# A change to a kernel

A Trainium2 kernel in raw Bass. Each change is traced through the code before it is run; then its result is given, and at the end why.

## The inputs

From the reference program:

~~~python
D_MODEL = 1024
BATCH = 1
SEQ = 512
DEPTH = 2
CHUNK = 64
N_MIXERS = 4
HEAD_DIM = 64
ROT_DIM = HEAD_DIM // 4
ROPE_THETA = 500000.0
NORM_EPS = 1e-6
QBLK = 128
NEG_INF = -1e30
A_HEADS = D_MODEL // HEAD_DIM
A_KV_HEADS = 4
WINDOW = 128
WIN_CHUNKS = WINDOW // CHUNK
B_HEADS = D_MODEL // (2 * HEAD_DIM)
C_HEADS = D_MODEL // HEAD_DIM
C_LOOKBACK = 8
MAX_REL = 256
D_HEADS = D_MODEL // HEAD_DIM
D_KV_HEADS = 4
IDX_HEADS = 8
IDX_DIM = 64
TOPK_MAX = 256
D_FF = 2816
CONV_W = 3
A_IN = (A_HEADS + 2 * A_KV_HEADS) * HEAD_DIM
B_IN = 3 * B_HEADS * 2 * HEAD_DIM
C_IN = 3 * C_HEADS * HEAD_DIM
D_IN = (D_HEADS + 2 * D_KV_HEADS) * HEAD_DIM + IDX_HEADS * IDX_DIM + IDX_DIM + IDX_HEADS
kernel_name = 'hybrid_chunk_causal_interleaved_trunk'
_drawn_inputs = setup_inputs
def setup_inputs(seed: int = 0) -> dict:
    key = jax.random.key(seed)
    ks = iter(jax.random.split(key, 32))
    f32 = jnp.float32
    def w(shape, fan_in):
        return jax.random.normal(next(ks), shape, f32) * fan_in ** -0.5
    def gain(shape):
        return 1.0 + 0.02 * jax.random.normal(next(ks), shape, f32)
    def small(shape, sc):
        return sc * jax.random.normal(next(ks), shape, f32)
    na, nb, nc, nd = (_n_layers_of(i) for i in range(N_MIXERS))
    x = jax.random.normal(next(ks), (BATCH, SEQ, D_MODEL), f32)
    offset = jax.random.randint(next(ks), (BATCH, 1), 0, 4096, dtype=jnp.int32)
    positions = (offset + jnp.arange(SEQ, dtype=jnp.int32)[None, :]).astype(jnp.int32)
    return {
        'x': x,
        'positions': positions,
        'attn_norm': gain((DEPTH, D_MODEL)),
        'ffn_norm': gain((DEPTH, D_MODEL)),
        'ffn_w_up': w((DEPTH, D_MODEL, 2 * D_FF), D_MODEL),
        'ffn_conv_w': w((DEPTH, CONV_W, D_FF), CONV_W),
        'ffn_conv_b': small((DEPTH, D_FF), 0.02),
        'ffn_w_down': w((DEPTH, D_FF, D_MODEL), D_FF),
        'a_w_in': w((na, D_MODEL, A_IN), D_MODEL),
        'a_sinks': small((na, A_HEADS), 0.5),
        'a_w_out': w((na, A_HEADS * HEAD_DIM, D_MODEL), A_HEADS * HEAD_DIM),
        'b_w_in': w((nb, D_MODEL, B_IN), D_MODEL),
        'b_lam_q1': small((nb, HEAD_DIM), 0.1),
        'b_lam_k1': small((nb, HEAD_DIM), 0.1),
        'b_lam_q2': small((nb, HEAD_DIM), 0.1),
        'b_lam_k2': small((nb, HEAD_DIM), 0.1),
        'b_subln': gain((nb, 2 * HEAD_DIM)),
        'b_w_out': w((nb, B_HEADS * 2 * HEAD_DIM, D_MODEL), B_HEADS * 2 * HEAD_DIM),
        'c_w_in': w((nc, D_MODEL, C_IN), D_MODEL),
        'c_rel_bias': small((nc, C_HEADS, 2 * MAX_REL + 1), 0.1),
        'c_w_out': w((nc, C_HEADS * HEAD_DIM, D_MODEL), C_HEADS * HEAD_DIM),
        'd_w_in': w((nd, D_MODEL, D_IN), D_MODEL),
        'd_idx_knorm': gain((nd, IDX_DIM)),
        'd_w_out': w((nd, D_HEADS * HEAD_DIM, D_MODEL), D_HEADS * HEAD_DIM),
        'final_norm': gain((D_MODEL,)),
    }
def setup_inputs(seed=0):
    import zlib
    import numpy as np
    out = dict(_drawn_inputs(seed))
    spreads = {}
    factors = {'attn_norm': 2.726,
     'ffn_conv_b': 3.625,
     'a_sinks': 64.0,
     'b_lam_q2': 190.151,
     'b_subln': 49.122,
     'final_norm': 23.215}
    for name, (base, spread) in spreads.items():
        noise = np.random.default_rng([zlib.crc32(name.encode()), seed]).standard_normal(out[name].shape)
        drawn = base * np.exp(spread * noise) if base else spread * noise
        out[name] = __import__('jax').numpy.asarray(drawn.astype(out[name].dtype))
    for name, factor in factors.items():
        out[name] = (out[name] * factor).astype(out[name].dtype)
    return out
~~~

## The kernel

This version passes the check below. Parts that the changes do not touch are left out, as marked.

~~~python
from contextlib import ExitStack
from itertools import chain
import math
import concourse.bass as bass
from concourse import mybir
P = 128
T = 512
NT = T // P
D = 1024
KC = D // P
HD = 64
UW = 384
F = 2816
FB = F // P
# ... lines 15 to 17 left out
SCALE = HD ** -0.5
# ... lines 19 to 24 left out
UA, UB = 4, 8
FIRST_BACK = 3
OUT_BLOCKS = ((3, 3), (0, 3), (6, 2))
OUT_SLOT = (0, 1, 1)
OB = len(OUT_BLOCKS)
# ... lines 30 to 35 stand in the diff
        ("attnB", UB, KC * UW, 3, 4), ("outB", OB, None, 1, 4),
# ... lines 37 to 48 stand in the diff
F32 = mybir.dt.float32
F32R = mybir.dt.float32r
BF16 = mybir.dt.bfloat16
I32 = mybir.dt.int32
class Chain:
    def __init__(self, eng, sem):
        self.eng, self.sem, self.base, self.k = eng, sem, 0, 0
    def link(self, ins):
        ins.then_inc(self.sem, 1)
        self.k += 1
        self.eng.wait_ge(self.sem, self.base + self.k)
# ... lines 60 to 62 left out
    def enter(self, r, per, at=0):
        self.start, self.per = self.base + self.k - per * at, per
        self.base, self.k = r * per + self.start, 0
    def leave(self, turns):
        assert self.k == self.per, (self.k, self.per)
        self.base, self.k = self.start + self.per * turns, 0
def trunk(nc, x, positions, attn_norm, ffn_norm, ffn_w_up, ffn_conv_w, ffn_conv_b, ffn_w_down,
# ... lines 70 to 72 left out
    with ctx:
        def sb(name, shape, dt=F32, stack=ctx):
            return stack.enter_context(nc.sbuf_tensor(name, shape, dt))
        def sem(name):
            return ctx.enter_context(nc.semaphore(name))
# ... lines 78 to 84 stand in the diff
        with ExitStack() as st:
            h_hi = sb("h_hi", [P, KC, T], F32R, st)
        x_rows = sb("x_rows", [P, KC, T])
        h_lo = sb("h_lo", [P, KC, T], F32R)
        w_hi = sb("w_hi", [P, 2, KC * UW], F32R)
# ... lines 90 to 95 stand in the diff
        vecs = sb("vecs", [P, 240])
        vecT = vecs[:, 0:2 * R_ALL].rearrange("p (l r) -> p l r", l=2)
# ... lines 98 to 129 left out
        with ExitStack() as st:
            u_all = sb("u_all", [P, FB, T], F32, st)
# ... lines 132 to 143 stand in the diff
            vrow = sb("vrow", [P, 2, P], F32, st)
            pos_i = sb("pos_i", [NT, P], I32, st)
# ... lines 146 to 150 left out
            turns = sb("turns", [P, NT, HALF], F32, st)
            angneg = sb("angneg", [P, NT, HALF], F32, st)
# ... lines 153 to 158 stand in the diff
        LAST_MS = 4
        SQUARES_AT = (0, 3)
# ... lines 161 to 170 left out
        raw_landed = [sem("raw_landed0"), sem("raw_landed1")]
        hi_done = sem("hi_done")
        lo_done = sem("lo_done")
# ... lines 174 to 195 left out
        sslo_done = sem("sslo_done")
# ... lines 197 to 219 left out
        olo_done = sem("olo_done")
# ... lines 221 to 228 left out
        up_done = sem("up_done")
        conv_done = sem("conv_done")
        silu_done = sem("silu_done")
        u_done = sem("u_done")
        uhi_done = sem("uhi_done")
        ulo_done = sem("ulo_done")
# ... lines 235 to 240 stand in the diff
        y_ln = sem("y_ln")
        y_root = sem("y_root")
# ... lines 243 to 252 left out
        def first_x(kc, t=None):
# ... lines 254 to 287 left out
        def shifted(kept, tensor, u, half):
            rows = slice(half * HD, (half + 1) * HD)
# ... lines 290 to 293 left out
        block = ctx.enter_context(nc.Block())
        def first(ph):
            return PHASES[ph][0]
# ... lines 297 to 302 stand in the diff
        def out_block(dc):
            for b, (dc0, n) in enumerate(OUT_BLOCKS):
# ... lines 305 to 310 left out
        def part_done(ph, i, c=None):
            n = parts(ph)
            return i * n + (PHASES[ph][6] + (n if c is None else c + 1))
# ... lines 314 to 317 left out
        def in_turn(ph):
            return (1, 0) if ph == "down0" else range(parts(ph))
# ... lines 320 to 326 left out
        LAST = {"A": UA - 1, "B": UB - 1}
        def fill_no(kind, u, c):
# ... lines 329 to 336 stand in the diff
                eng.wait_ge(proj_done, i * NT + (NT * (UNIT0[ph[4]] + 1)))
# ... lines 338 to 344 stand in the diff
                eng.wait_ge(down_used, i + ((FB - 1) * l + 1))
        @block.sync
        def _(sp):
            xv = x.rearrange("b (t p) d -> p (b t) d", p=P)
            for t in range(2):
                sp.dma_start(x_tok[:, t, 0:T], xv[:, t, 0:T]).then_inc(x_first[t], 16)
            def load_attn(ph, s, i, chunks, signal):
                w, qw, kvw = (a_w_in, 256, 64) if ph == "attnA" else (b_w_in, P, P)
                wv = w[0].rearrange("(k p) n -> p k n", p=P)
                rv = raw[:, s, :].rearrange("p (k n) -> p k n", k=KC)
                sp.dma_start(rv[:, chunks, 0:qw], wv[:, chunks, bass.ds(i * qw, qw)]).then_inc(signal, 16)
                for side in range(2):
                    at = qw + side * kvw
                    sp.dma_start(rv[:, chunks, at:at + kvw],
                                 wv[:, chunks, bass.ds(i * kvw + (D if side == 0 else v_at(ph)), kvw)])\
                      .then_inc(signal, 16)
            def load(ph, s, turn, wait):
# ... lines 362 to 367 stand in the diff
                if ph[:4] == "attn":
                    load_attn(ph, s, i, slice(0, KC), raw_landed[s])
                elif ph[:3] == "out":
                    w = a_w_out if ph == "outA" else b_w_out
                    wv = w[0].rearrange("(k p) n -> p k n", p=P)
                    dc0, n = OUT_BLOCKS[s + turn]
                    rv = raw[:, s, 0:cols(ph, s + turn)].rearrange("p (k n) -> p k n", k=KC)
                    sp.dma_start(rv, wv[:, :, bass.ds(dc0 * P, n * P)])\
                      .then_inc(raw_landed[s], 16)
                elif ph[:2] == "up":
                    wv = ffn_w_up[int(ph[2])].rearrange("(k p) n -> p k n", p=P)
                    rv = raw[:, s, 0:cols(ph)].rearrange("p (k g n) -> p k g n", k=KC, g=2)
                    for g in range(2):
                        sp.dma_start(rv[:, :, g, :], wv[:, :, bass.ds(i * P + g * F, P)])\
                          .then_inc(raw_landed[s], 16)
                else:
# ... lines 384 to 389 stand in the diff
                n = CONVW * FB
                sp.dma_start(vrow[R_CONVW:R_CONVW + n, l, :],
# ... lines 392 to 408 left out
            sp.dma_start(vrow[R_SUBLN:R_SUBLN + 1, 1, :], b_subln).then_inc(vec_landed, 16)
            sp.dma_start(sink_in[:, :], a_sinks.partition_broadcast(P)).then_inc(sink_landed, 16)
            for i, v in enumerate((b_lam_q1, b_lam_k1, b_lam_q2, b_lam_k2)):
                sp.dma_start(lam[:, i, :], v.partition_broadcast(P)).then_inc(lam_landed, 16)
            for ph in ORDER:
# ... lines 414 to 426 stand in the diff
                            load(ph, s, r, "own")
            ov = out.rearrange("b (t p) d -> p (b t) d", p=P)
            half = D // 2
# ... lines 430 to 438 left out
        def _(pool):
# ... lines 440 to 445 left out
            pool.memset(ones_d, 1.0 / D).then_inc(const_done, 1)
            pool.memset(eps[:, :], EPS).then_inc(const_done, 1)
            pool.wait_ge(const_done, CONSTS)
# ... lines 449 to 454 stand in the diff
                pe.matmul(out_, a_lo, b_hi, start=start, stop=False)
                pe.matmul(out_, a_hi, b_lo, start=False, stop=False)
                return pe.matmul(out_, a_hi, b_hi, start=False, stop=stop)
# ... lines 458 to 856 left out
            def out_projection(l):
                pe.wait_ge(olo_done, NT * UA + UB * l)
                ph = ("outA", "outB")[l]
                for dc in range(KC):
# ... lines 861 to 863 left out
                    for c in range(parts(ph)):
                        n = KC // parts(ph)
                        rows = range(max(ahead, c * n), (c + 1) * n)
                        if rows:
                            pe.wait_ge(lo_done, part_done(ph, out_block(dc)[0], c))
                            out_products(l, dc, rows)
            ahead_b = stream_b()
            start_unit0("A")
            for u in range(UA - 2):
# ... lines 873 to 879 stand in the diff
                    if not is_first:
                        pe.wait_ge(u_done, r * 2 + (FB * l + s - 1))
                    wh = w_hi[:, s, 0:cols(ph)].rearrange("p (k g n) -> p k g n", k=KC, g=2)
                    wl = w_lo[:, s, 0:cols(ph)].rearrange("p (k g n) -> p k g n", k=KC, g=2)
# ... lines 884 to 890 stand in the diff
                            pe.wait_ge(hlo_done, KC * norm + kc + 1)
                        if is_first and s == 1 and g == 0 and kc == SQUARES_AT[l]:
                            mean_square(norm)
# ... lines 894 to 907 stand in the diff
                begun = set()
                for s, bank in order:
                    dc = turned(bank)
                    part = dc * parts(ph) // KC
                    if (s, part) not in begun:
                        pe.wait_ge(lo_done, part_done(ph, r * 2 + s, turn_of(ph, r * 2 + s, part)))
# ... lines 914 to 921 stand in the diff
                                stop=(is_last and s == 1))
                    if is_last and s == 1:
# ... lines 924 to 931 left out
            def down_tok_pair(r, is_first, is_last):
                ph = "down1"
                if is_first:
                    order = [(0, 2), (0, 3), (0, 0), (0, 1)] + [(1, t) for t in range(NT)]
                elif is_last:
                    order = [(0, 0), (0, 1), (1, 0), (0, 2), (1, 1), (1, 2)]
                else:
                    order = [(s, t) for s in range(2) for t in range(NT)]
                order = [(s, t, h) for s, t in order for h in range(2)]
# ... lines 941 to 946 stand in the diff
                for s, t, h in order:
                    if (s, h) not in begun:
                        pe.wait_ge(lo_done, part_done(ph, r * 2 + s, h))
# ... lines 950 to 957 stand in the diff
                                w_hi[:, s, c], w_lo[:, s, c],
                                start=(is_first and s == 0 and t < TURNED), stop=(is_last and s == 1))
                    if is_last and s == 1:
                        ins.then_inc(down_done, 1)
                    elif (s, t, h) == [x for x in order if x[0] == s][-1]:
# ... lines 963 to 970 stand in the diff
                        down_pair(l, r, False, False)
# ... lines 972 to 987 left out
        def _(act):
            def high(ph, s, turn, used=None, c=0, wait=None):
                if c >= parts(ph):
                    return
                n = cols(ph, s + turn if ph[:3] == "out" else 0) // parts(ph)
                at = slice(c * n, (c + 1) * n)
                first = c == (1 if ph == "down0" else 0)
                if used is not None and first:
                    wait_used(act, *used)
                if first if wait is None else wait:
                    act.wait_ge(raw_landed[s], landed(ph, s, turn) if isinstance(turn, int)
                                else turn * (16 * PHASES[ph][3]) + landed(ph, s, 0))
                act.activation(w_hi[:, s, at], raw[:, s, at], ACT.Copy).then_inc(hi_done, 1)
# ... lines 1001 to 1008 left out
            def high_whole(ph, b):
                for c in in_turn(following(ph, b)):
                    high_after(ph, b, c)
# ... lines 1012 to 1233 left out
            def after_out(l):
# ... lines 1235 to 1243 left out
                high_after(ph, 2)
                act.wait_ge(ss_done, KC * norm)
# ... lines 1246 to 1271 stand in the diff
                    for s in range(2):
                        wait_used(act, down, r * 2 + s)
# ... lines 1274 to 1405 left out
        def _(dve):
            own = Chain(dve, dve_self)
            def low_w(ph, s, i, c=0):
                if c >= parts(ph):
                    return
                n = cols(ph, i if ph[:3] == "out" else 0) // parts(ph)
                at = slice(c * n, (c + 1) * n)
                dve.wait_ge(hi_done, part_done(ph, i, turn_of(ph, i, c)))
                dve.tensor_tensor(w_lo[:, s, at], raw[:, s, at], w_hi[:, s, at].bitcast(F32),
                                  ALU.subtract).then_inc(lo_done, 1)
# ... lines 1416 to 1422 left out
            def low_whole(ph, b):
                for c in in_turn(following(ph, b)):
                    low_after(ph, b, c)
# ... lines 1426 to 1462 left out
            def low_qk(kind, u, c):
                dve.wait_ge(thi_done, fill_no(kind, u, c))
                src = ps[:, qk_bank(kind, u, c), :]
                if kind == "A" and c == 2:
                    for e in range(2):
                        rows = slice(e * HD, (e + 1) * HD)
                        ins = dve.tensor_tensor(keys_by_parity(kz_lo[rows, e, :]), src[rows, :]
# ... lines 1470 to 1473 left out
                elif kind == "A":
                    ins = dve.tensor_tensor(head_queries(qt_lo)[:, :, c, :], src.rearrange("p (g q) -> p g q", g=2 * NT),
# ... lines 1476 to 1613 left out
            def low_out_a(u, t):
                dve.wait_ge(ohi_done, NT * u + t + 1)
                for e in range(2):
                    dst, src = outputs_a(ot_lo, u, t, e)
                    ins = dve.tensor_tensor(dst, src, outputs_a(ot_hi, u, t, e)[0].bitcast(F32),
# ... lines 1619 to 1753 left out
            def low_u(l, s, f):
                dve.wait_ge(uhi_done, f + (FB * l + 1))
                dve.tensor_tensor(u_lo[:, s, :], u_all[:, bass.ds(f, 1), :].rearrange("p a b -> p (a b)"),
                                  u_hi[:, s, :].bitcast(F32), ALU.subtract).then_inc(ulo_done, 1)
            def gate(l, s, f):
# ... lines 1759 to 1765 stand in the diff
                                                  in1=c[:, 1:], op0=ALU.mult, op1=ALU.add))
                dve.scalar_tensor_tensor(out=c[:, 2:], in0=a[:, 0:T - 2], scalar=w(R_CONVW),
                                         in1=c[:, 2:], op0=ALU.mult, op1=ALU.add).then_inc(conv_done, 1)
                dve.wait_ge(conv_done, f + (FB * l + 1))
                own.link(dve.tensor_tensor(a, ps[:, 2 * s + 1, :], rstd[:, :], ALU.mult))
                dve.wait_ge(silu_done, f + (FB * l + 1))
                dve.tensor_tensor(u_all[:, bass.ds(f, 1), :].rearrange("p a b -> p (a b)"), gated[:, s, :],
                                  a, ALU.mult).then_inc(u_done, 1)
            def turn_x(n):
                for k in range(2 * n, 2 * n + 2):
# ... lines 1776 to 1799 stand in the diff
                        for c in in_turn(down):
                            low_w(down, s, r * 2 + (s + 2), c)
# ... lines 1802 to 1965 left out
~~~

## The check

Each version is built for the chip and then run in the instruction-level simulator with its race detector on. The run must end, and the outputs must be finite and agree with the reference within bounds. A version can fail by a data race, a semaphore race, a deadlock, NaN or inf, wrong values, a read of memory that it has not written, or a refusal by the build. The simulator fills memory that was never written with NaN and refuses most reads of bytes that still belong to an earlier tile.

## Change 1, to the kernel above

~~~diff
--- before.py
+++ after.py
@@ -30,6 +30,7 @@
 PHASES = {}
 _first = _parts = 0
 _landed = (0, 0)
+PLAIN = (14, 6)
 for _name, _n, _cols, _dmas, _cut in (
         ("attnA", UA, KC * UW, 3, 4), ("outA", OB, None, 1, 4),
         ("up0", FB, KC * 2 * P, 2, 1), ("down0", FB, D, 1, 2),
@@ -37,12 +38,20 @@
         ("up1", FB, KC * 2 * P, 2, 1), ("down1", FB, D, 1, 2)):
     PHASES[_name] = (_first, _n, _cols, _dmas, _landed, _cut, _parts)
     _first += _n
-    _landed = tuple(_landed[_s] + 16 * _dmas * ((_n + _s) // 2) for _s in range(2))
-    _parts += _cut * _n
+    _plain = PLAIN[int(_name[2])] if _name[:2] == "up" else _n
+    _landed = tuple(_landed[_s] + 16 * _dmas * ((_plain + _s) // 2) + 48 * ((_n - _plain) // 2) for _s in range(2))
+    _parts += _cut * _plain
 ORDER = list(PHASES)
 R_CONVW, R_CONVB, R_ATTN, R_FFN, R_SUBLN, R_ALL = 0, 66, 88, 96, 104, 105
 CONSTS = 1 + HALF + 2
 TURNED = 2
+HK = KC // 2
+HT = T // 2
+QC = HK * P
+HALF_D = D // 2
+OPERANDS = ("B11", "B21", "B22", "T3", "T2", "T1", "T4")
+NEGATED = ("T1", "T2")
+SUM_COLS = 1024
 ALU = mybir.AluOpType
 ACT = mybir.ActivationFunctionType
 AX = mybir.AxisListType
@@ -78,7 +87,6 @@
         ident = sb("ident", [P, P])
         ones_r = sb("ones_r", [P, P], F32R)
         ones_d = ones_r[:, :].bitcast(F32)
-        spare = sb("spare", [P, 3 * P], BF16)
         nb = sb("nb", [P, NT, 4])
         sd = sb("sd", [P, NT, 4])
         y_ss, y_bias, y_rstd = nb[:, :, 0:2], sd[:, 0, :], sd[:, 1, :]
@@ -90,6 +98,8 @@
         w_lo = sb("w_lo", [P, 2, KC * UW], F32R)
         xT = sb("xT", [P, KC, T])
         raw = sb("raw", [P, 2, KC * UW])
+        with ExitStack() as st:
+            b21_ops = sb("b21_ops", [P, 2, 2 * T], F32R, st)
         htmp = sb("htmp", [P, 2, T])
         sq = sb("sq", [P, 2, T])
         rstd = sb("rstd", [P, T])
@@ -132,12 +142,20 @@
             u_align = sb("u_align", [P, 64], F32, st)
             u_hi = sb("u_hi", [P, 2, T], F32R, st)
             u_lo = sb("u_lo", [P, 2, T], F32R, st)
+            with ExitStack() as st_n:
+                conv_first = sb("conv_first", [P, T], F32, st_n)
+                s4_hi = sb("s4_hi", [P, QC], F32R, st_n)
+                gated_first = sb("gated_first", [P, T], F32, st_n)
+                s4_lo = sb("s4_lo", [P, QC], F32R, st_n)
             conv = sb("conv", [P, 2, T], F32, st)
             gated = sb("gated", [P, 2, T], F32, st)
             normed = sb("normed", [P, 2, T], F32, st)
-            ssacc = sb("ssacc", [P, T], F32, st)
-            ss_hi = sb("ss_hi", [P, T], F32R, st)
-            ss_lo = sb("ss_lo", [P, T], F32R, st)
+            with ExitStack() as st_n:
+                ssacc = sb("ssacc", [P, T], F32, st_n)
+                ss_hi = sb("ss_hi", [P, T], F32R, st_n)
+                ss_lo = sb("ss_lo", [P, T], F32R, st_n)
+            b22_ops = sb("b22_ops", [P, 2, HK * HT], F32R, st)
+            s4_raw = sb("s4_raw", [P, QC], F32, st)
         with ExitStack() as st:
             x_tok = sb("x_tok", [P, NT, D], F32, st)
             grow = sb("grow", [KC, P], F32, st)
@@ -153,6 +171,28 @@
             lam = sb("lam", [P, 4, HD], F32, st)
             sink_in = sb("sink_in", [P, UA * 4], F32, st)
             angcos = sb("angcos", [P, NT, HALF], F32, st)
+        w_sums = [nc.dram_tensor(f"w_sums{l}", (4 * HALF_D, (FB - PLAIN[l]) * P), F32) for l in range(2)]
+        def quarter(ap):
+            return ap.rearrange("p (k t) -> p k t", k=HK)
+        def pair_of(tensor, n):
+            return tensor[:, 2 * n:2 * n + 2, :].rearrange("p k t -> p (k t)")
+        op_hi = {"B11": pair_of(u_hi, 0), "B21": b21_ops[:, 0, :], "B22": b22_ops[:, 0, :]}
+        op_lo = {"B11": pair_of(u_lo, 0), "B21": b21_ops[:, 1, :], "B22": b22_ops[:, 1, :]}
+        for n, o in enumerate(OPERANDS[3:]):
+            op_hi[o], op_lo[o] = pair_of(h_hi, n), pair_of(h_lo, n)
+        op_hi = {o: quarter(a) for o, a in op_hi.items()}
+        op_lo = {o: quarter(a) for o, a in op_lo.items()}
+        hn = u_all[:, FB - KC:FB, :]
+        def hn_block(i, j):
+            return hn[:, i * HK:(i + 1) * HK, j * HT:(j + 1) * HT]
+        SOURCE = {"B11": (0, 0), "B12": (0, 1), "B21": (1, 0), "B22": (1, 1),
+                  "T1": (0, 0), "T3": (0, 1), "T2": (1, 1), "T4": (1, 0)}
+        def op_source(o):
+            return hn_block(*SOURCE[o])
+        def halves(ap):
+            return ap.rearrange("p (h t) -> p h t", h=2)
+        normed_parts = normed[:, :, :].rearrange("p a (h t) -> p (a h) t", h=2)
+        m1_kept, u2_kept = normed_parts[:, 2, :], normed_parts[:, 3, :]
         ps = ctx.enter_context(nc.psum_tensor("ps", [P, 8, T], F32))
         PJ, TB, OBK = (0, 1), 6, 7
         OUT_BANKS = (3, 2, 5, 0, 1, TB, 4, OBK)
@@ -235,6 +275,23 @@
         down_used = sem("down_used")
         down_done = sem("down_done")
         x_turned = sem("x_turned")
+        sum_landed = sem("sum_landed")
+        s4_landed = sem("s4_landed")
+        hn_done = sem("hn_done")
+        t_sum = sem("t_sum")
+        h_left = sem("h_left")
+        ophi_done = sem("ophi_done")
+        oplo_done = sem("oplo_done")
+        whi_done = sem("whi_done")
+        wlo_done = sem("wlo_done")
+        s4hi_done = sem("s4hi_done")
+        s4lo_done = sem("s4lo_done")
+        first_bank = sem("first_bank")
+        products_done = sem("products_done")
+        m1_out = sem("m1_out")
+        c22_done = sem("c22_done")
+        c12_done = sem("c12_done")
+        c0_done = sem("c0_done")
         x_added = sem("x_added")
         y_sq = sem("y_sq")
         y_based = sem("y_based")
@@ -297,6 +354,9 @@
         def n_blocks(ph):
             return PHASES[ph][1]
         def landed(ph, s, turn):
+            if ph[:2] == "up" and turn >= PLAIN[int(ph[2])] // 2:
+                plain = PLAIN[int(ph[2])] // 2
+                return PHASES[ph][4][s] + 32 * plain + 48 * (turn - plain + 1)
             return PHASES[ph][4][s] + 16 * PHASES[ph][3] * (turn + 1)
         def cols(ph, i=0):
             return KC * P * OUT_BLOCKS[i][1] if ph[:3] == "out" else PHASES[ph][2]
@@ -329,8 +389,17 @@
             return u * QFILLS[kind] + (FILL0[kind] + c + 1)
         def tile_no(kind, u, t):
             return u * NT + (NT * UNIT0[kind] + t + 1)
+        def nth(l, f):
+            return f + ((FB - PLAIN[0] if l else 0) - PLAIN[l] + 1)
+        def is_block(f, *blocks):
+            return isinstance(f, int) and f in blocks
+        def classical(l, f):
+            return f + (PLAIN[0] * l + 1)
         def layer(ph):
             return 0 if first(ph) < first("attnB") else 1
+        def sums_in(l):
+            blocks = [HALF_D // P * (FB - PLAIN[m]) * P // SUM_COLS for m in range(l + 1)]
+            return sum(blocks) * 8 * 16
         def wait_used(eng, ph, i):
             l = layer(ph)
             if ph[:4] == "attn":
@@ -338,7 +407,7 @@
             elif ph[:3] == "out":
                 eng.wait_ge(oproj_done, KC * l + sum(OUT_BLOCKS[i]))
             elif ph[:2] == "up":
-                eng.wait_ge(up_done, i + (FB * l + 1))
+                eng.wait_ge(up_done, classical(l, i))
             elif isinstance(i, int) and i == FB - 1:
                 eng.wait_ge(down_done, KC * (l + 1))
             else:
@@ -362,6 +431,8 @@
                 i = 2 * turn + s
                 if wait == "own":
                     sp.wait_ge(lo_done, part_done(ph, 1 if ph[:3] == "out" else i - 2))
+                elif wait == "before" and ph[:4] == "down":
+                    sp.wait_ge(wlo_done, 2 * nth(layer(ph), FB - 2 + s))
                 elif wait == "before":
                     q = ORDER[ORDER.index(ph) - 1]
                     sp.wait_ge(lo_done, part_done(q, n_blocks(q) - 2 + s))
@@ -384,6 +455,34 @@
                     wv = ffn_w_down[int(ph[4])].rearrange("(f p) n -> p f n", p=P)
                     sp.dma_start(raw[:, s, 0:D], wv[:, bass.ds(i, 1), :])\
                       .then_inc(raw_landed[s], 16)
+            def load_fourth(l, f):
+                if not is_block(f, PLAIN[l]):
+                    sp.wait_ge(s4lo_done, nth(l, f) - 1)
+                elif l:
+                    sp.wait_ge(s4lo_done, FB - PLAIN[0])
+                if is_block(f, PLAIN[l]):
+                    sp.wait_ge(sslo_done, l + 1)
+                sv = w_sums[l].rearrange("(q k p) n -> p (q k) n", p=P, k=HK)
+                at = f * P - PLAIN[l] * P
+                sp.dma_start(s4_raw[:, :].rearrange("p (k n) -> p k n", k=HK),
+                             sv[:, 3 * HK:4 * HK, bass.ds(at, P)]).then_inc(s4_landed, 16)
+            def load_seven(l, s, f):
+                if is_block(f, PLAIN[l], PLAIN[l] + 1):
+                    sp.wait_ge(lo_done, part_done(f"up{l}", f - 2))
+                    sp.wait_ge(sum_landed, sums_in(l))
+                else:
+                    sp.wait_ge(wlo_done, nth(l, f) * 2 - 4)
+                wv = ffn_w_up[l].rearrange("(k p) n -> p k n", p=P)
+                sv = w_sums[l].rearrange("(q k p) n -> p (q k) n", p=P, k=HK)
+                rv = raw[:, s, :].rearrange("p (k n) -> p k n", n=P)
+                sp.dma_start(rv[:, 0:HK, :], wv[:, HK:KC, bass.ds(f * P + F, P)]).then_inc(raw_landed[s], 16)
+                sp.dma_start(rv[:, HK:HK + KC, :], wv[:, :, bass.ds(f * P, P)]).then_inc(raw_landed[s], 16)
+                sp.dma_start(rv[:, HK + KC:, :], sv[:, 0:3 * HK, bass.ds(f * P - PLAIN[l] * P, P)])\
+                  .then_inc(raw_landed[s], 16)
+                if is_block(f, PLAIN[l]):
+                    load_fourth(l, f)
+                elif not is_block(f, PLAIN[l] + 1):
+                    load_fourth(l, f - 1)
             def v_at(ph):
                 return D + 256 if ph == "attnA" else 2 * D
             def vectors(l):
@@ -414,13 +513,24 @@
                 for s in range(2):
                     if ph != ORDER[0]:
                         load(ph, s, 0, "before")
-                if ph == "up1":
-                    sp.wait_ge(olo_done, NT * UA + UB)
+                if ph == "down1":
+                    sp.wait_ge(products_done, nth(1, FB - 1))
                     sp.dma_start(gain_end.rearrange("p a b -> p (a b)"), final_norm.partition_broadcast(P))\
                       .then_inc(gain_end_landed, 16)
                 if n_blocks(ph) <= 4:
                     for s in range(2) if ph[:3] != "out" else (1,):
                         load(ph, s, 1, "own")
+                elif ph[:2] == "up":
+                    l = layer(ph)
+                    with sp.Fori(1, PLAIN[l] // 2) as r:
+                        for s in range(2):
+                            load(ph, s, r, "own")
+                    for s in range(2):
+                        load_seven(l, s, PLAIN[l] + s)
+                    with sp.Fori(PLAIN[l] // 2 + 1, FB // 2) as r:
+                        for s in range(2):
+                            load_seven(l, s, r * 2 + s)
+                    load_fourth(l, FB - 1)
                 else:
                     with sp.Fori(1, n_blocks(ph) // 2) as r:
                         for s in range(2):
@@ -449,6 +559,30 @@
             for tensor in (kz_hi, kz_lo):
                 for e in range(2):
                     pool.memset(tensor[(1 - e) * HD:(2 - e) * HD, e, :].bitcast(F32), 0.0).then_inc(kz_done, 1)
+            def weight_sums(l, rows, c, done):
+                wv, sums = ffn_w_up[l], w_sums[l]
+                a, gate = PLAIN[l] * P + c, PLAIN[l] * P + c + F
+                def part(half, at):
+                    return wv[half * HALF_D + rows:half * HALF_D + rows + P, at:at + SUM_COLS]
+                s1, s3, s2, s4 = (sums[q * HALF_D + rows:q * HALF_D + rows + P, c:c + SUM_COLS] for q in range(4))
+                pool.dma_start(s1, part(1, gate)).then_inc(sum_landed, 16)
+                pool.dma_start(s3, part(0, a)).then_inc(sum_landed, 16)
+                pool.dma_start(s2, part(0, a)).then_inc(sum_landed, 16)
+                pool.dma_start(s4, part(1, a)).then_inc(sum_landed, 16)
+                pool.wait_ge(sum_landed, done + 4 * 16)
+                pool.dma_start(s1, part(0, gate), accum_op=ALU.add, max_dma_last_dim=4 * SUM_COLS).then_inc(sum_landed, 16)
+                pool.dma_start(s3, part(0, gate), accum_op=ALU.add, max_dma_last_dim=4 * SUM_COLS).then_inc(sum_landed, 16)
+                pool.wait_ge(sum_landed, done + 6 * 16)
+                pool.dma_start(s2, s1, accum_op=ALU.add, max_dma_last_dim=4 * SUM_COLS).then_inc(sum_landed, 16)
+                pool.wait_ge(sum_landed, done + 7 * 16)
+                pool.dma_start(s4, s2, accum_op=ALU.add, max_dma_last_dim=4 * SUM_COLS).then_inc(sum_landed, 16)
+                pool.wait_ge(sum_landed, done + 8 * 16)
+            done = 0
+            for l in range(2):
+                for c in range(0, (FB - PLAIN[l]) * P, SUM_COLS):
+                    for rows in range(0, HALF_D, P):
+                        weight_sums(l, rows, c, done)
+                        done += 8 * 16
         @block.tensor
         def _(pe):
             def hi_lo(out_, a_hi, a_lo, b_hi, b_lo, start, stop):
@@ -873,7 +1007,7 @@
                 unit_a(u)
             unit_a_before_last(UA - 2)
             unit_a_last(UA - 1)
-            def up_pair(l, r, is_first):
+            def up_pair(l, r, is_first, is_last=False):
                 ph, norm = f"up{l}", NORM["F0"] if l == 0 else NORM["F1"]
                 for s in range(2):
                     pe.wait_ge(lo_done, part_done(ph, r * 2 + s))
@@ -884,7 +1018,7 @@
                     if is_first:
                         pe.wait_ge(x_ready, KC * norm + 5)
                     order = [(g, kc) for g in range(2) for kc in range(KC)]
-                    if is_first and s == 0:
+                    if (is_first and s == 0) or (is_last and s == 1):
                         order.sort(key=lambda x: x[1])
                     for g, kc in order:
                         if is_first and s == 0 and g == 0:
@@ -894,14 +1028,41 @@
                         ins = hi_lo(ps[:, 2 * s + g, :], wh[:, kc, g, :], wl[:, kc, g, :],
                                     h_hi[:, kc, :], h_lo[:, kc, :], start=(kc == 0),
                                     stop=(kc == KC - 1))
+                        if is_last and s == 1 and g == 1 and kc in (1, 3, 5):
+                            ins.then_inc(h_left, 1)
                     ins.then_inc(up_done, 1)
+            def product(l, f, bank, half, w_high, w_low, o):
+                if is_block(f, PLAIN[l]):
+                    pe.wait_ge(oplo_done, len(OPERANDS) * l + OPERANDS.index(o) + 1)
+                out_ = ps[:, bank, half * HT:(half + 1) * HT]
+                for kc in range(HK):
+                    c = slice(kc * P, (kc + 1) * P)
+                    ins = hi_lo(out_, w_high[:, c], w_low[:, c], op_hi[o][:, kc, :], op_lo[o][:, kc, :],
+                                start=(kc == 0), stop=(kc == HK - 1))
+                return ins
+            def seven_products(l, s, f):
+                pe.wait_ge(wlo_done, nth(l, f) * 2)
+                if is_block(f, PLAIN[l] + 1):
+                    pe.wait_ge(u_done, FB * l + PLAIN[l])
+                elif not is_block(f, PLAIN[l]):
+                    pe.wait_ge(c12_done, nth(l, f) - 2)
+                at = 4 - 4 * s
+                def part(n):
+                    return w_hi[:, s, n * QC:(n + 1) * QC], w_lo[:, s, n * QC:(n + 1) * QC]
+                product(l, f, at, 0, *part(1), "B11")
+                product(l, f, at, 1, *part(4), "T3").then_inc(first_bank, 1)
+                product(l, f, at + 1, 0, *part(2), "B21")
+                product(l, f, at + 1, 1, *part(5), "T2")
+                product(l, f, at + 2, 1, *part(3), "T1")
+                product(l, f, at + 2, 0, *part(0), "T4")
+                pe.wait_ge(s4lo_done, nth(l, f))
+                product(l, f, at + 3, 0, s4_hi[:, :], s4_lo[:, :], "B22").then_inc(products_done, 1)
             def down_pair(l, r, is_first, is_last):
                 ph = f"down{l}"
                 order = [(s, dc) for s in range(2) for dc in range(KC)]
                 if is_first:
                     h = KC // 2
-                    order = [(0, dc) for dc in [*range(h, KC), 0, 1]] + [(1, dc) for dc in range(h, KC)] + \
-                            [(0, 2), (0, 3)] + [(1, dc) for dc in range(h)]
+                    order = [(s, dc) for s in range(2) for dc in [*range(h, KC), *range(h)]]
                 if is_last:
                     h = KC // 2
                     order = order[:h] + [(1 - k, dc + h * k) for dc in range(h) for k in range(2)] + order[-h:]
@@ -914,8 +1075,8 @@
                         if not begun & {(s, 0), (s, 1)}:
                             pe.wait_ge(ulo_done, r * 2 + (FB * l + s + 1))
                         begun.add((s, part))
-                    if is_first and s == 0 and bank in (0, 2):
-                        pe.wait_ge(u_done, FB * (l + 1) - (1 if bank == 0 else 0))
+                    if is_first and s == 0 and bank in (0, KC // 2):
+                        pe.wait_ge(c12_done, nth(l, FB - 1 if bank == 0 else FB - 2))
                     c = slice(dc * P, (dc + 1) * P)
                     ins = hi_lo(ps[:, bank, :], w_hi[:, s, c], w_lo[:, s, c],
                                 u_hi[:, s, :], u_lo[:, s, :], start=(is_first and s == 0),
@@ -941,6 +1102,7 @@
                 if is_last:
                     order += [(s, NT - 1, h) for h in range(2) for s in range(2)]
                 if is_first:
+                    pe.wait_ge(c12_done, nth(1, FB - 2))
                     seed(2)
                     seed(3)
                 begun = set()
@@ -950,8 +1112,8 @@
                         if not begun & {(s, 0), (s, 1)}:
                             pe.wait_ge(ulo_done, r * 2 + (FB + s + 1))
                         begun.add((s, h))
-                    if is_first and s == 0 and t < 2 and h == 0:
-                        pe.wait_ge(u_done, 2 * FB - 1 + t)
+                    if is_first and s == 0 and t == 0 and h == 0:
+                        pe.wait_ge(c12_done, nth(1, FB - 1))
                     tok = slice(t * P, (t + 1) * P)
                     c = slice(h * T, (h + 1) * T)
                     ins = hi_lo(ps[:, 2 * t + h, :], u_hi[:, s, tok], u_lo[:, s, tok],
@@ -963,8 +1125,14 @@
                         ins.then_inc(down_used, 1)
             def feed_forward(l):
                 up_pair(l, 0, True)
-                with pe.Fori(1, FB // 2) as r:
+                with pe.Fori(1, PLAIN[l] // 2 - 1) as r:
                     up_pair(l, r, False)
+                up_pair(l, PLAIN[l] // 2 - 1, False, True)
+                for s in range(2):
+                    seven_products(l, s, PLAIN[l] + s)
+                with pe.Fori(PLAIN[l] // 2 + 1, FB // 2) as r:
+                    for s in range(2):
+                        seven_products(l, s, r * 2 + s)
                 if l == 0:
                     down_pair(l, 0, True, False)
                     with pe.Fori(1, FB // 2 - 1) as r:
@@ -1246,26 +1414,111 @@
                 act.activation(ss_hi[:, :], ssacc[:, :], ACT.Copy).then_inc(sshi_done, 1)
                 rsqrt(norm, rstd[:, :], ps[:, TB, :])
             def high_u(l, s, f):
+                if is_block(f, 0):
+                    act.wait_ge(first_bank, nth(l, FB - 1))
                 act.wait_ge(u_done, f + (FB * l + 1))
                 act.activation(u_hi[:, s, :], u_all[:, bass.ds(f, 1), :], ACT.Copy).then_inc(uhi_done, 1)
             def silu(l, s, f):
                 act.wait_ge(conv_done, f + (FB * l + 1))
                 act.activation(gated[:, s, :], conv[:, s, :], ACT.Silu).then_inc(silu_done, 1)
+            def op_high(l, o):
+                if o[0] == "T":
+                    act.wait_ge(t_sum, 4 * l + 4)
+                    n = ("T3", "T2", "T1", "T4").index(o)
+                    if n == 3:
+                        act.wait_ge(up_done, classical(l, PLAIN[l] - 1))
+                    else:
+                        act.wait_ge(h_left, 3 * l + n + 1)
+                else:
+                    act.wait_ge(hn_done, KC * (l + 1))
+                act.activation(op_hi[o], op_source(o), ACT.Copy, scale=-1.0 if o in NEGATED else 1.0)\
+                   .then_inc(ophi_done, 1)
+            def seven_high(l, s, f):
+                if is_block(f, PLAIN[l], PLAIN[l] + 1):
+                    act.wait_ge(up_done, classical(l, f - 2))
+                    act.wait_ge(raw_landed[s], landed(f"up{l}", s, (f - s) // 2))
+                else:
+                    act.wait_ge(products_done, nth(l, f) - 2)
+                    act.wait_ge(raw_landed[s], landed(f"up{l}", s, (f - s) // 2) if isinstance(f, int)
+                                else f * 24 + (landed(f"up{l}", s, PLAIN[l] // 2) - 24 * (PLAIN[l] + s)))
+                act.activation(w_hi[:, s, :], raw[:, s, :], ACT.Copy).then_inc(whi_done, 1)
+            def fourth_high(l, f):
+                act.wait_ge(s4_landed, nth(l, f) * 16)
+                if is_block(f, PLAIN[l]):
+                    act.wait_ge(u_done, FB * l + PLAIN[l])
+                else:
+                    act.wait_ge(products_done, nth(l, f) - 1)
+                act.activation(s4_hi[:, :], s4_raw[:, :], ACT.Copy).then_inc(s4hi_done, 1)
+            def m1_from(l, s, f):
+                act.wait_ge(first_bank, nth(l, f))
+                if is_block(f, PLAIN[l]):
+                    act.wait_ge(u_done, FB * l + PLAIN[l])
+                else:
+                    act.wait_ge(c12_done, nth(l, f) - 1)
+                act.activation(m1_kept, ps[:, 4 - 4 * s, 0:HT], ACT.Copy).then_inc(m1_out, 1)
+            def first_tap(l, f):
+                act.wait_ge(c12_done, nth(l, f))
+                act.wait_ge(u_done, f + FB * l)
+                act.activation(conv[:, 0, :], normed[:, 0, :], ACT.Identity,
+                               bias=vecT[:, l, bass.ds(f + R_CONVB, 1)],
+                               scale=vecT[:, l, bass.ds(f + (R_CONVW + 2 * FB), 1)]).then_inc(c0_done, 1)
+            def silu_in_place(l, f):
+                act.wait_ge(conv_done, f + (FB * l + 1))
+                act.activation(conv[:, 0, :], conv[:, 0, :], ACT.Silu).then_inc(silu_done, 1)
+            def down_high(l, s):
+                act.wait_ge(products_done, nth(l, FB - 2 + s))
+                for c in in_turn(f"down{l}"):
+                    high(f"down{l}", s, 0, None, c)
             def feed_forward(l):
                 up, down = f"up{l}", f"down{l}"
                 act.preload_act_table_set("silu_and_others")
-                with act.Fori(0, FB // 2 - 1) as r:
-                    for s in range(2):
-                        high(up, s, r + 1, (up, r * 2 + s))
-                        silu(l, s, r * 2 + s)
-                for s in range(2):
-                    high_whole(up, FB - 2 + s)
-                    if l == 0 and s == 1:
-                        high_u(l, s, s)
-                        silu(l, s, FB - 2 + s)
-                    else:
-                        silu(l, s, FB - 2 + s)
-                        high_u(l, s, s)
+                p = PLAIN[l]
+                def block(f, s):
+                    high(up, s, (f - s) // 2 + 1, (up, f))
+                    silu(l, s, f)
+                if p > 6:
+                    with act.Fori(0, p // 2 - 3) as r:
+                        for s in range(2):
+                            high(up, s, r + 1, (up, r * 2 + s))
+                            silu(l, s, r * 2 + s)
+                block(p - 6, 0)
+                block(p - 5, 1)
+                op_high(l, "B11")
+                block(p - 4, 0)
+                op_high(l, "B21")
+                op_high(l, "B22")
+                block(p - 3, 1)
+                seven_high(l, 0, p)
+                silu(l, 0, p - 2)
+                op_high(l, "T3")
+                op_high(l, "T2")
+                op_high(l, "T1")
+                op_high(l, "T4")
+                seven_high(l, 1, p + 1)
+                silu(l, 1, p - 1)
+                fourth_high(l, p)
+                m1_from(l, 0, p)
+                def seven(s, f):
+                    fourth_high(l, f)
+                    seven_high(l, 1 - s, f + 1)
+                    first_tap(l, f - 1)
+                    m1_from(l, s, f)
+                    silu_in_place(l, f - 1)
+                seven(1, p + 1)
+                seven(0, p + 2)
+                with act.Fori(p // 2 + 1, FB // 2 - 1) as r:
+                    for f in range(1, 3):
+                        seven(f % 2, r * 2 + f)
+                fourth_high(l, FB - 1)
+                down_high(l, 0)
+                first_tap(l, FB - 2)
+                m1_from(l, 1, FB - 1)
+                high_u(l, 0, 0)
+                high_u(l, 1, 1)
+                silu_in_place(l, FB - 2)
+                down_high(l, 1)
+                first_tap(l, FB - 1)
+                silu_in_place(l, FB - 1)
                 if l == 1:
                     act.preload_act_table_set("natural_log_exp_and_others")
                 with act.Fori(0, FB // 2 - 1) as r:
@@ -1759,7 +2012,7 @@
                 def w(row):
                     return vecT[:, l, bass.ds(f + row, 1)]
                 a, c = normed[:, s, :], conv[:, s, :]
-                dve.wait_ge(up_done, f + (FB * l + 1))
+                dve.wait_ge(up_done, classical(l, f))
                 own.link(dve.tensor_tensor(a, ps[:, 2 * s, :], rstd[:, :], ALU.mult))
                 own.link(dve.tensor_scalar(c, a, w(R_CONVW + 2 * FB), w(R_CONVB), ALU.mult, ALU.add))
                 own.link(dve.scalar_tensor_tensor(out=c[:, 1:], in0=a[:, 0:T - 1], scalar=w(R_CONVW + FB),
@@ -1776,24 +2029,131 @@
                     a, c = slice(k // 4 * 32, k // 4 * 32 + 32), slice(k % 4 * 32, k % 4 * 32 + 32)
                     dve.transpose(out=x_turn[c, 0:TURNED, :, a], in_=xT_tiles[a, 0:TURNED, :, c])\
                        .then_inc(x_turned, 1)
+            def normed_h(l, chunks):
+                for kc in chunks:
+                    dve.scalar_tensor_tensor(out=hn[:, kc, :], in0=xT[:, kc, :],
+                                             scalar=vecT[:, l, R_FFN + kc:R_FFN + kc + 1], in1=rstd[:, :],
+                                             op0=ALU.mult, op1=ALU.mult).then_inc(hn_done, 1)
+            def t_source(l, n, o, plus, minus):
+                if n == 0:
+                    dve.wait_ge(oplo_done, len(OPERANDS) * l + 3)
+                else:
+                    dve.wait_ge(t_sum, 4 * l + n)
+                dve.tensor_tensor(op_source(o), op_source(plus), op_source(minus), ALU.subtract).then_inc(t_sum, 1)
+            def op_low(l, o):
+                dve.wait_ge(ophi_done, len(OPERANDS) * l + OPERANDS.index(o) + 1)
+                if o[0] == "T":
+                    n = ("T3", "T2", "T1", "T4").index(o)
+                    if n == 3:
+                        dve.wait_ge(up_done, classical(l, PLAIN[l] - 1))
+                    else:
+                        dve.wait_ge(h_left, 3 * l + n + 1)
+                dve.scalar_tensor_tensor(out=op_lo[o], in0=op_source(o), scalar=-1.0 if o in NEGATED else 1.0,
+                                         in1=op_hi[o].bitcast(F32), op0=ALU.mult, op1=ALU.subtract)\
+                   .then_inc(oplo_done, 1)
+            def seven_low(l, s, f, half):
+                n = 3 * QC
+                at = slice(half * n, (half + 1) * n)
+                dve.wait_ge(whi_done, nth(l, f))
+                dve.tensor_tensor(w_lo[:, s, at], raw[:, s, at], w_hi[:, s, at].bitcast(F32), ALU.subtract)\
+                   .then_inc(wlo_done, 1)
+            def fourth_low(l, f):
+                dve.wait_ge(s4hi_done, nth(l, f))
+                dve.tensor_tensor(s4_lo[:, :], s4_raw[:, :], s4_hi[:, :].bitcast(F32), ALU.subtract)\
+                   .then_inc(s4lo_done, 1)
+            def outputs(l, s, f):
+                at = 4 - 4 * s
+                dve.wait_ge(products_done, nth(l, f))
+                dve.wait_ge(m1_out, nth(l, f))
+                own.link(dve.tensor_tensor(normed_parts[:, 0:4:3, :], halves(ps[:, at + 1, :]),
+                                           m1_kept.unsqueeze(1).broadcast_to((P, 2, HT)), ALU.add))
+                own.link(dve.tensor_tensor(m1_kept, ps[:, at, HT:T], u2_kept, ALU.add))
+                dve.tensor_tensor(halves(gated[:, 0, :]), halves(ps[:, at + 2, :]),
+                                  m1_kept.unsqueeze(1).broadcast_to((P, 2, HT)), ALU.add).then_inc(c22_done, 1)
+                own.link(dve.tensor_tensor(u2_kept, ps[:, at + 3, 0:HT], u2_kept, ALU.add))
+                dve.tensor_tensor(normed[:, 0, HT:T], ps[:, at + 2, HT:T], u2_kept, ALU.add).then_inc(c12_done, 1)
+            def taps(l, f):
+                def w(row):
+                    return vecT[:, l, bass.ds(f + row, 1)]
+                a, c = normed[:, 0, :], conv[:, 0, :]
+                dve.wait_ge(c0_done, nth(l, f))
+                own.link(dve.scalar_tensor_tensor(out=c[:, 1:], in0=a[:, 0:T - 1], scalar=w(R_CONVW + FB),
+                                                  in1=c[:, 1:], op0=ALU.mult, op1=ALU.add))
+                dve.scalar_tensor_tensor(out=c[:, 2:], in0=a[:, 0:T - 2], scalar=w(R_CONVW),
+                                         in1=c[:, 2:], op0=ALU.mult, op1=ALU.add).then_inc(conv_done, 1)
+            def gated_u(l, f):
+                dve.wait_ge(c22_done, nth(l, f))
+                dve.wait_ge(silu_done, f + (FB * l + 1))
+                dve.scalar_tensor_tensor(out=u_all[:, bass.ds(f, 1), :].rearrange("p a b -> p (a b)"),
+                                         in0=gated[:, 0, :], scalar=-1.0, in1=conv[:, 0, :], op0=ALU.mult,
+                                         op1=ALU.mult).then_inc(u_done, 1)
+            def down_low(l, s):
+                for c in in_turn(f"down{l}"):
+                    low_w(f"down{l}", s, s, c)
             def feed_forward(l):
                 up, down = f"up{l}", f"down{l}"
                 dve.wait_ge(rstd_done, (NORM["F0"] if l == 0 else NORM["F1"]) + 1)
-                with dve.Fori(0, FB // 2 - 1) as r:
-                    own.enter(r, 8)
-                    for s in range(2):
-                        gate(l, s, r * 2 + s)
-                        low_w(up, s, r * 2 + (s + 2))
+                p = PLAIN[l]
+                if p > 6:
+                    with dve.Fori(0, p // 2 - 3) as r:
+                        own.enter(r, 8)
+                        for s in range(2):
+                            gate(l, s, r * 2 + s)
+                            low_w(up, s, r * 2 + (s + 2))
+                    own.leave(p // 2 - 3)
+                gate(l, 0, p - 6)
+                low_w(up, 0, p - 4)
+                normed_h(l, range(HK))
+                gate(l, 1, p - 5)
+                low_w(up, 1, p - 3)
+                normed_h(l, range(HK, KC))
+                op_low(l, "B11")
+                gate(l, 0, p - 4)
+                low_w(up, 0, p - 2)
+                op_low(l, "B21")
+                op_low(l, "B22")
+                t_source(l, 0, "T1", "B12", "B11")
+                gate(l, 1, p - 3)
+                low_w(up, 1, p - 1)
+                t_source(l, 1, "T3", "B22", "B12")
+                t_source(l, 2, "T2", "B22", "T1")
+                t_source(l, 3, "T4", "T2", "B21")
+                gate(l, 0, p - 2)
+                seven_low(l, 0, p, 0)
+                seven_low(l, 0, p, 1)
+                op_low(l, "T3")
+                op_low(l, "T2")
+                op_low(l, "T1")
+                op_low(l, "T4")
+                gate(l, 1, p - 1)
+                fourth_low(l, p)
+                seven_low(l, 1, p + 1, 0)
+                seven_low(l, 1, p + 1, 1)
+                def seven(s, f):
+                    outputs(l, 1 - s, f - 1)
+                    fourth_low(l, f)
+                    seven_low(l, 1 - s, f + 1, 0)
+                    taps(l, f - 1)
+                    seven_low(l, 1 - s, f + 1, 1)
+                    gated_u(l, f - 1)
+                seven(1, p + 1)
+                seven(0, p + 2)
+                with dve.Fori(p // 2 + 1, FB // 2 - 1) as r:
+                    own.enter(r, 8, p // 2 + 1)
+                    for f in range(1, 3):
+                        seven(f % 2, r * 2 + f)
                 own.leave(FB // 2 - 1)
-                for s in range(2):
-                    if l == 0 and s == 1:
-                        low_whole(up, FB - 2 + s)
-                        low_u(l, s, s)
-                        gate(l, s, FB - 2 + s)
-                    else:
-                        gate(l, s, FB - 2 + s)
-                        low_whole(up, FB - 2 + s)
-                        low_u(l, s, s)
+                outputs(l, 0, FB - 2)
+                fourth_low(l, FB - 1)
+                down_low(l, 0)
+                taps(l, FB - 2)
+                low_u(l, 0, 0)
+                gated_u(l, FB - 2)
+                outputs(l, 1, FB - 1)
+                low_u(l, 1, 1)
+                down_low(l, 1)
+                taps(l, FB - 1)
+                gated_u(l, FB - 1)
                 def low_pair(r):
                     for s in range(2):
                         low_u(l, s, r * 2 + (s + 2))
~~~

### Trace

1. The diff in order.
 - `PLAIN = (14, 6)`; the `_landed` and `_parts` sums change.
 - `spare` goes; `b21_ops` lies under `htmp`/`sq`, `s4_hi` under `conv[1]`, `s4_lo` under `gated[1]`, `b22_ops` over `ssacc`/`ss_hi`/`ss_lo`; `s4_raw` follows.
 - DRAM `w_sums`; 17 semaphores; `landed`, `wait_used`, `load` change.
 - SP gains `load_seven`/`load_fourth`; the `gain_end` load moves.
 - Pool forms weight sums by accumulating DMA.
 - PE gains `seven_products` over banks 4-7 and 0-3; the first waits of down change.
 - ACT and DVE gain operand splits, recombination, taps and new tails.

2. Is the algebra right? With a0, a1, g0, g1, the sums are s1=g0+g1, s3=a0+g0, s2=a0+s1, s4=a1+s2. Taking the gate row negative, Winograd's S1=-s1, S2=-s2, S3=s3, S4=s4, with T1=B12-B11, T3=B22-B12, T2=B22-T1, T4=T2-B21. `NEGATED` flips T1 and T2, and A22·T4 becomes minus g1·T4, so C21=U3+g1·T4. `outputs` forms P1+P2, U2=P1+P6, U3=U2+P7, U3+{g1T4,P5}, U2+P3, then +P5. The gate comes out negative and `gated_u` has `scalar=-1.0`. `hn` holds `rstd`, which the new outputs no longer multiply by. The values agree.

3. Do raw's columns match? `rv` has 24 blocks: g1 (4), a0 and a1 (8), s1, s3, s2 (12). `part(1)`=a0 with B11, `part(4)`=s3 with T3, `part(2)`=a1 with B21, `part(5)`=s2 with T2, `part(3)`=s1 with T1, `part(0)`=g1 with T4. All match.

4. Pool sums: four copies, then `done + 4 * 16`; two accumulates, `+6*16`; s2 reads s1, `+7*16`; s4 reads s2, `+8*16`. The Trainium skill's DMA page says only the full completion count means landed and that an accumulate must not be in flight beside another access of the same bytes; each wait is a full total. `sums_in(0)`=4·128=512, `sums_in(1)`=12·128=1536. Columns end at 2816 and 5632, in bounds.

5. Landed counts: up0 gives each slot 7·32+4·48; `landed(up0,0,7)` is base+224+48. In the loop `f*24 + landed(...) - 24*(p+s)` adds 48 per two blocks. `_parts` counts 14 and 6 up blocks, matching `low_w`: l=0 loop trips 0..3 make blocks 2..9, then 10,11,12,13; l=1 makes 2..5 without a loop. ACT's `(f - s)//2 + 1` names the same blocks.

6. `nth`: l=0 f=14→1, 21→8; l=1 f=6→9, 21→24. `wlo_done` is two per block: SP loading f=16 waits 3·2-4=2, block 14's halves. Down's first loads wait 14 and 16 in layer 0. Raw is free in each case.

7. The chain: `outputs` links three and `taps` one, so two blocks give 8. `enter(r, 8, p//2+1)` subtracts the trips before the loop, and `leave(FB//2-1)` restores trip 10. The assertion holds.

8. Could the T operands overwrite h while PE reads? The last up block is sorted by kc; `h_left` comes after g=1 at kc 1, 3, 5, so chunk pairs 0-1, 2-3, 4-5 are finished. T4 waits for `up_done` of block p-1. Both ACT and DVE wait. PE's first use waits `oplo_done` for each operand.

9. Does `hn` in `u_all[14:22]` collide with u? Layer 0's plain blocks write 0..13; `gated_u(14)` comes after all `op_low` on DVE, and ACT's reads precede through `ophi_done`. Layer 1's hn is written after down0's `low_u`/`high_u` have read the blocks. In-place T writes wait for `oplo_done` 3, then `t_sum` in turn. Closed.

10. Aliases. `b21_ops` is 8192 bytes, exactly `htmp`+`sq`; the mean square that reads `sq` precedes `rstd_done`, which precedes hn. `fourth_high(p)` waits `u_done` of gate p-1, so `conv[1]` and `gated[1]` are idle. `m1_kept`/`u2_kept` in `normed[1]` are guarded by the same wait. B11 lies in `u_hi`/`u_lo`; `high_u(0)` waits `first_bank` of block 21, posted after B11's final product.

11. PSUM: block p takes banks 4-7, whose earlier readers precede `rstd_done`, which DVE waits on before the `wlo_done` PE needs. Block p+1 takes 0-3 after `u_done` 14 (l=0). Block 16 waits `c12_done` 1, the last read of 4-7. `m1_from` reads a bank only after both halves are finished, while PE has moved to the next bank. The skill's PSUM page says a new start clears bits and not data, so one finished half survives the other's start. Each DVE op has one PSUM input.

12. Recombination hazards: ACT's next `m1_from` waits the preceding `c12_done`; `first_tap` waits `c12_done` and the previous u; `taps` waits `c0_done`; `gated_u` waits `c22_done` and silu. DVE rewrites `normed[0]` after `c0_done` was waited on, so ACT's read is over.

13. Deadlock, start: `seven_high(p)` needs raw from SP, which needs lo of p-2 and the Pool sums, neither behind this ACT instruction. DVE finishes all four T sources before gate p-2. Middle: for block 15, s4 is loaded after raw of 16, which needs only wlo 2. `fourth_high(15)` needs product 14, whose s4 is already split. `seven_high(16)` needs `products_done` 1.

14. Deadlock, tail: `low_u(0,0)` precedes `gated_u(20)`, and ACT's `high_u` needs `first_bank` of 21, for which PE needs wlo 16 and c12 of 19, both ready. `silu_in_place(20)` needs taps 20, issued before `low_u`. `outputs(21)` needs s4lo 8, already issued. `down_high(1)` waits product 21. The order is acyclic.

15. Down's first banks: bank 4 waits c12 of 20 and bank 0 c12 of 21; down1's seeds wait 20 and t=0 waits 21. `gain_end` waits product 24; its address is in omitted lines.

16. Space: weights and raw 73728, h/x buffers 49152, `htmp`+`sq`+`rstd` 10240, FFN arena 45056+256+8192+12288+8192+2048=76032: 209152. Adding `ident`, `ones_r`, `nb`, `sd`, `vecs` (2112) gives 211264 of about 212992. Left-out allocations prevent a complete total; `spare` gives back 768. Whether left-out lines name `spare` or wait on old `up_done` totals is not shown.

17. The forecast is a pass. The riskiest access is the T operands over live h chunks, closed by `h_left` after g=1 in the sorted order and, for T4, by `up_done`. The residual doubt is the tight SBUF total, with an alias in omitted lines second.

Verdict before the run: it passes the check (chance of passing: 77 in 100).

### Result

The version passed the check. It also gave the right result on a Trainium2 chip.

## Why change 1 passed

A near version failed with a data race:

~~~text
PsumBankConflict: PSUM bank conflict (core 0): Activation READ(ps) and the earlier PE WRITE(ps) both use PSUM bank 4, partitions 0-31, and nothing orders them: the earlier instruction is PE instruction #1674 and engine Activation is only synchronized with PE instructions through #1626.
Prior Instruction I-2296 :  PE Matmult out=[dt.float32@ps_set+2304:[[4096, 128], [1, 256]]] in=[dt.float32r@h_hi_set+2816:[[4096, 128], [1, 256]], dt.float32r@w_hi_set+2432:[[6144, 128], [1, 128]]] start_tensor_calc=False stop_tensor_calc=True tile_size=(128, 128) tile_position=(0, 0) 
[cut]
~~~

From that version to this one (the hunks that bear on the fault; 6 others are left out):

~~~diff
--- before.py
+++ after.py
@@ -50,5 +50,5 @@
 QC = HK * P
 HALF_D = D // 2
-OPERANDS = ("B11", "B21", "B22", "T2", "T1", "T3", "T4")
+OPERANDS = ("B11", "B21", "B22", "T3", "T2", "T1", "T4")
 NEGATED = ("T1", "T2")
 SUM_COLS = 1024
@@ -1050,9 +1050,9 @@
                 def part(n):
                     return w_hi[:, s, n * QC:(n + 1) * QC], w_lo[:, s, n * QC:(n + 1) * QC]
-                product(l, f, at, 0, *part(1), "B11").then_inc(first_product, 1)
+                product(l, f, at, 0, *part(1), "B11")
+                product(l, f, at, 1, *part(4), "T3").then_inc(first_bank, 1)
                 product(l, f, at + 1, 0, *part(2), "B21")
                 product(l, f, at + 1, 1, *part(5), "T2")
                 product(l, f, at + 2, 1, *part(3), "T1")
-                product(l, f, at, 1, *part(4), "T3")
                 product(l, f, at + 2, 0, *part(0), "T4")
                 pe.wait_ge(s4lo_done, nth(l, f))
@@ -1451,5 +1451,5 @@
                 act.activation(s4_hi[:, :], s4_raw[:, :], ACT.Copy).then_inc(s4hi_done, 1)
             def m1_from(l, s, f):
-                act.wait_ge(first_product, nth(l, f))
+                act.wait_ge(first_bank, nth(l, f))
                 if is_block(f, PLAIN[l]):
                     act.wait_ge(u_done, FB * l + PLAIN[l])
~~~

The place most easily broken is the ACT read in `m1_from`, which takes half 0 of the first product bank while PE is still computing the block. `m1_from` waits `first_bank`, and that increment sits on `product(l, f, at, 1, *part(4), "T3")`, the last write PE makes to bank `at` for the block. The next block uses the other four banks. The block after that returns only behind a `c12_done` wait, and DVE reaches that increment only after waiting `m1_out`.

In the near version `first_product` was posted after the B11 product in half 0, and T3's product into half 1 came after B21, T2 and T1. ACT could therefore read bank 4 while PE wrote it. The message fits: out offset 2304 is 4·512+256, bank 4 half 1; `w_hi` offset 2432 is 4·512+3·128, `part(4)` at kc 3; `h_hi` offset 2816 is 2·1024+3·256, T3's place in that version's order. That is the last kc of T3's product. The ACT reader is not printed; likely it is `m1_from`.

The deciding rule is in the message and in the Trainium skill's PSUM page: two engines conflict on one bank and quadrant even at disjoint columns. Moving T3 forward makes it the first T operand that PE uses, and the new `OPERANDS` order, with the `op_high` and `op_low` calls in the same order, splits it first, so that PE need not wait for T2 and T1.

The trace in hindsight. The forecast was right. Step 11 decided it: "`m1_from` reads a bank only after both halves are finished", which is exactly the property the near version lacked. Step 17 nevertheless ranked the T operands over live h chunks as riskiest; `h_left`, with `up_done` for T4, does close those. The recounts agree: `sums_in` 512 and 1536, `nth` 1, 8, 9 and 24, eight links per pair of blocks, 211264 bytes for the printed buffers. Steps 15 and 16 left open the address of `gain_end`, the omitted allocations, and omitted uses of `spare` or old `up_done` totals; the passing build and run settle these for the checker, and the chip gave the right result.

To carry over. When an engine starts reading a PSUM bank before the whole block is done, check that the increment it waits on follows the producer's last write anywhere in that bank, not only in the columns read.
